# A change to a kernel

A Trainium2 kernel in raw Bass. Each change is traced through the code before it is run; then its result is given, and at the end why.

## The inputs

From the reference program:

~~~python
D_MODEL = 2048
BATCH = 1
SEQ = 256
DEPTH = 2
CHUNK = 64
EPS = 1e-6
A_BLOCK = 128
A_GROUPS = 4
A_WIDTH = D_MODEL // 2
A_GROUP_DIM = A_WIDTH // A_GROUPS
B_WINDOWS = (2, 4, 8, 16)
B_GROUPS = len(B_WINDOWS)
B_WIDTH = D_MODEL // 2
B_GROUP_DIM = B_WIDTH // B_GROUPS
EVEN_IN = 2 * A_WIDTH + B_WIDTH
EVEN_MIX = A_WIDTH + B_WIDTH
C_HEADS = 16
C_HEAD_DIM = 128
C_WIDTH = C_HEADS * C_HEAD_DIM
Q_BLOCK = 128
ODD_IN = 3 * C_WIDTH + C_HEADS
D_FF = 5632
CONV_WIDTH = 3
N_EVEN = (DEPTH + 1) // 2
N_ODD = DEPTH // 2
kernel_name = 'hybrid_gmlp_pool_fox_encoder'
_drawn_inputs = setup_inputs
def setup_inputs(seed: int = 0) -> dict:
    key = jax.random.key(seed)
    ks = jax.random.split(key, 20)
    f32 = jnp.float32
    def nrm(k, shape, scale):
        return jax.random.normal(k, shape, f32) * scale
    return {
        'x': nrm(ks[0], (BATCH, SEQ, D_MODEL), 1.0),
        'norm_mix_g': 1.0 + nrm(ks[1], (DEPTH, D_MODEL), 0.05),
        'norm_ffn_g': 1.0 + nrm(ks[2], (DEPTH, D_MODEL), 0.05),
        'final_norm_g': 1.0 + nrm(ks[3], (D_MODEL,), 0.05),
        'w_in_even': nrm(ks[4], (N_EVEN, D_MODEL, EVEN_IN), D_MODEL ** -0.5),
        'ln_v_g': 1.0 + nrm(ks[5], (N_EVEN, A_GROUPS, A_GROUP_DIM), 0.05),
        'ln_v_b': nrm(ks[6], (N_EVEN, A_GROUPS, A_GROUP_DIM), 0.02),
        'w_spatial': nrm(ks[7], (N_EVEN, A_GROUPS, A_BLOCK, A_BLOCK), A_BLOCK ** -0.5),
        'b_spatial': 1.0 + nrm(ks[8], (N_EVEN, A_GROUPS, A_BLOCK), 0.1),
        'w_pool': nrm(ks[9], (N_EVEN, B_GROUPS, B_GROUP_DIM, B_GROUP_DIM), B_GROUP_DIM ** -0.5),
        'pool_scale': 1.0 + nrm(ks[10], (N_EVEN, B_WIDTH), 0.1),
        'w_out_even': nrm(ks[11], (N_EVEN, EVEN_MIX, D_MODEL), EVEN_MIX ** -0.5),
        'w_in_odd': nrm(ks[12], (N_ODD, D_MODEL, ODD_IN), D_MODEL ** -0.5),
        'b_forget': jax.random.uniform(ks[13], (N_ODD, C_HEADS), f32, 1.0, 5.0),
        'w_out_odd': nrm(ks[14], (N_ODD, C_WIDTH, D_MODEL), C_WIDTH ** -0.5),
        'w_up': nrm(ks[15], (DEPTH, D_MODEL, 2 * D_FF), D_MODEL ** -0.5),
        'conv_w': nrm(ks[16], (DEPTH, CONV_WIDTH, 2 * D_FF), CONV_WIDTH ** -0.5),
        'conv_b': nrm(ks[17], (DEPTH, 2 * D_FF), 0.02),
        'w_down': nrm(ks[18], (DEPTH, D_FF, D_MODEL), D_FF ** -0.5),
    }
def setup_inputs(seed=0):
    import zlib
    import numpy as np
    out = dict(_drawn_inputs(seed))
    spreads = {}
    factors = {'ln_v_g': 3.074, 'ln_v_b': 7.312, 'conv_b': 3.409}
    for name, (base, spread) in spreads.items():
        noise = np.random.default_rng([zlib.crc32(name.encode()), seed]).standard_normal(out[name].shape)
        drawn = base * np.exp(spread * noise) if base else spread * noise
        out[name] = __import__('jax').numpy.asarray(drawn.astype(out[name].dtype))
    for name, factor in factors.items():
        out[name] = (out[name] * factor).astype(out[name].dtype)
    return out
~~~

## The kernel

This version passes the check below. Parts that the changes do not touch are left out, as marked.

~~~python
from contextlib import ExitStack
import concourse.bass as bass
from concourse import mybir
ALU = mybir.AluOpType
ACT = mybir.ActivationFunctionType
F32 = mybir.dt.float32
F32R = mybir.dt.float32r
AX_X = mybir.AxisListType.X
P = 128
RING = 4
LEAD = 3
PIECE = 2048
KC = 16
TOK = 256
# ... lines 15 to 20 left out
def build(nc, x_in, norm_mix_g, norm_ffn_g, final_norm_g, w_in_even, ln_v_g, ln_v_b, w_spatial,
          b_spatial, w_pool, pool_scale, w_out_even, w_in_odd, b_forget, w_out_odd, w_up, conv_w,
          conv_b, w_down, out, c_dram, x_dram):
    D = x_in.shape[2]
# ... lines 25 to 28 left out
    NG = FT // GROUP
    AW = D // 2
    AG = ln_v_g.shape[1]
    GD = AW // AG
    assert (D, FF, GD, HEADS) == (2048, 5632, 256, 16) and x_in.shape[1] == TOK
# ... lines 34 to 55 left out
    X_READY = [0, A_OUT0, A_FFN[0] + 4 * (NG - 2), A_OUT1, A_FFN[1] + 4 * (NG - 1)]
# ... lines 57 to 63 left out
    OUT = out[0].rearrange("(t p) d -> p t d", p=P)
    X_COLUMNS = x_dram.rearrange("n a t i c -> n i a t c")
    X_BLOCKS = x_dram.rearrange("n a t i (k j b) -> n j a (t i k) b", k=4, j=4)
    with ExitStack() as ctx:
        def sb(name, shape, dt=F32):
            return ctx.enter_context(nc.sbuf_tensor(name, shape, dt))
        def sem(name):
            return ctx.enter_context(nc.semaphore(name))
        psT = ctx.enter_context(nc.psum_tensor("ps_turned", [P, 4, 512], F32))
        psA = ctx.enter_context(nc.psum_tensor("ps_straight", [P, 4, 512], F32))
        x = sb("x", [P, 2, D])
# ... lines 75 to 90 left out
        rstd = small[:, 16:18]
# ... lines 92 to 115 left out
        bf = work[0:HEADS, 3456:3457]
        bias = work[:, 4096:4864].rearrange("p (h k) -> p h k", h=2)
        f_wl = work[0:HEADS, 2064:2320]
        fl = work[0:HEADS, 2320:2576]
        fe = work[0:HEADS, 2576:2832]
        f_xl = work[0:HEADS, 4864:5120]
        sums = work[0:32, 4480:4736]
        cneg = work[0:HEADS, 4096:4352]
        probs = work[:, 4864:5248]
        wf_raw = work[:, 4864:5120]
        q_rstdT = work[:, 5248:5504]
        final_g = work[:, 0:2048]
        xT = [work[:, c0:c0 + 1024].rearrange("p (k t) -> p k t", k=4) for c0 in (0, 1024, 2048, 4096)]
        blocks = [work[:, c0:c0 + 1024] for c0 in (0, 1024)]
# ... lines 130 to 136 stand in the diff
        s_rows = sem("rows_landed")
        s_conv = sem("conv_rows_landed")
        s_sp = sem("spatial_landed")
        s_bs = sem("spatial_bias_landed")
        s_wf = sem("forget_weights_landed")
        s_fg = sem("final_gain_landed")
        s_high = sem("high_ready")
        s_x_a = sem("first_half_of_x_chunk0_landed")
        s_raw_a = sem("first_half_of_piece0_landed")
        s_high_a = sem("first_half_of_piece0_high")
        s_turn_a = sem("first_half_of_chunk0_turned")
        s_turned_a = sem("first_half_of_chunk0_h_ready")
        s_low = sem("low_ready")
        s_used = sem("piece_used")
        s_const = sem("constants_ready")
        s_vec = sem("vectors_turned")
        s_cols = sem("columns_ready")
        s_spT = sem("spatial_turned")
        s_WT = sem("spatial_weights_ready")
        s_wp = sem("pool_product_done")
        s_turn = sem("x_turned")
        s_column = [sem(f"x_column_stored{i}") for i in range(2)]
        s_blocks = [sem(f"x_blocks_landed{i}") for i in range(2)]
        s_turn_hi = sem("turned_high")
        s_turned = sem("h_ready")
        s_sq = sem("squares_summed")
        s_ms = sem("mean_square_ready")
        s_sd = sem("root_ready")
        s_rstd = sem("rstd_ready")
        s_spare = sem("low_half_copied")
        s_added = sem("panel_added")
        s_xadd = sem("x_added")
        s_z = sem("z_ready")
        s_mu = sem("z_mean_ready")
        s_zsq = sem("z_squares")
        s_var = sem("z_var_ready")
        s_zsd = sem("z_root_ready")
        s_zn = sem("z_normed")
        s_p = sem("pooled")
# ... lines 176 to 220 left out
        s_final = sem("final_rstd_ready")
        s_fin0 = sem("vector_part_ready")
        s_fin1 = sem("scalar_part_ready")
        s_out = sem("out_stored")
# ... lines 225 to 236 left out
        def last_sums(n, c0, c1):
            return psA[:, 0, 0:256] if c0 else psT[:, n, c0:c1]
        block = ctx.enter_context(nc.Block())
        @block.sync
        def _(sp):
            def load(c, src, r=0):
                if not (isinstance(r, int) and c < RING):
                    sp.wait_ge(s_low, at(c - RING + 1, 12, r))
                kk = src.shape[1]
                sp.dma_start(raw[:, c % RING, :].rearrange("p (k n) -> p k n", k=kk), src)\
# ... lines 247 to 249 left out
            sp.dma_start(x[:, :, 0:256], X_IN[:, :, 0:256]).then_inc(s_x_a, 16)
            sp.dma_start(x[:, :, 256:512], X_IN[:, :, 256:512]).then_inc(s_x[0], 16)
            sp.dma_start(piece0[:, 0:2, :], src[:, 0:2, :]).then_inc(s_raw_a, 16)
            sp.dma_start(piece0[:, 2:4, :], src[:, 2:4, :]).then_inc(s_raw[0], 16)
            for q in range(1, 4):
                if q == 1:
                    load(N_V0 + 1, quad(W_IN0, 0, 3))
                sp.dma_start(x[:, :, 512 * q:512 * q + 512], X_IN[:, :, 512 * q:512 * q + 512]).then_inc(s_x[q], 16)
                if q < 3:
                    load(N_V0 + 1 + q, quad(W_IN0, 1, 1 + q))
            sp.dma_start(rows[32:64, :], norm_ffn_g.rearrange("l (m p) -> (l m) p", p=P)).then_inc(s_rows, 16)
            sp.dma_start(rows[64:72, :], pool_scale[0].rearrange("(m p) -> m p", p=P)).then_inc(s_rows, 16)
            sp.dma_start(rows[72:80, :], ln_v_g[0].rearrange("g (m p) -> (g m) p", p=P)).then_inc(s_rows, 16)
            sp.dma_start(rows[80:88, :], ln_v_b[0].rearrange("g (m p) -> (g m) p", p=P)).then_inc(s_rows, 16)
            for l in range(2):
                sp.dma_start(conv_rows[:, l, 0:3, :], conv_w[l].rearrange("j (m p) -> m j p", p=P)).then_inc(s_conv, 16)
                sp.dma_start(conv_rows[:, l, 3, :], conv_b[l].rearrange("(m p) -> m p", p=P)).then_inc(s_conv, 16)
            sp.dma_start(w_sp, w_spatial[0].rearrange("g t s -> t g s")).then_inc(s_sp, 16)
            sp.dma_start(bs, b_spatial[0:1, :, :].to_broadcast([P, AG, P])).then_inc(s_bs, 16)
# ... lines 269 to 279 left out
            for n, (c, q) in enumerate(OUT0_ORDER):
                load(N_OUT0 + n, quad(W_OUT0, q, c))
            def load_ffn(l):
                B = N_FFN[l]
                def panels(c, g, pair, r=0):
                    for j, first in enumerate((0, FF)):
                        for k in range(2):
                            col = value(sp, at(512 * g + 256 * pair + first, 512, r))
                            load(c + 2 * j + k, W_UP[l][:, 8 * k:8 * k + 8, bass.ds(col, 256)], r)
                def down(c, g, r=0):
                    row = value(sp, at(4 * g, 4, r))
# ... lines 291 to 295 left out
                with sp.Fori(0, NG - 2) as r:
# ... lines 297 to 301 left out
                if l == 0:
                    for n, (second, q) in enumerate(LAST0):
                        row = 4 * (NG - 2 + second)
                        load(B + 124 + n, W_DOWN[l][:, row:row + 4, 512 * q:512 * q + 512])
                else:
                    down(B + 124, NG - 2)
                    down(B + 128, NG - 1)
            load_ffn(0)
            def load_heads(r):
                first = N_MIX1 - 12
                col = value(sp, at(2 * D - 512, 512, r))
                for q in range(4):
                    load(first + q, W_IN1[:, 4 * q:4 * q + 4, bass.ds(col, 512)], r)
                for pair in range(2):
                    for j in range(2):
# ... lines 317 to 327 stand in the diff
                    sp.wait_ge(s_turn, 4 * 2 + n - 1)
                for j in range(4):
                    sp.dma_start(blocks[n % 2][32 * j:32 * j + 32, :].rearrange("p (m b) -> p m b", b=32),
# ... lines 331 to 359 stand in the diff
            pool.wait_ge(s_const, 1)
            pool.affine_select(out=ident[:, :], in_=ident[:, :], compare_op=ALU.not_equal, fill=1.0, base=0,
                               pattern=[[-1, P]], channel_multiplier=1).then_inc(s_const, 1)
            pool.memset(ones[:, :], 1.0).then_inc(s_const, 1)
            for t in range(15):
                last = pool.memset(inv_count[:, t:t + 1], 1.0 / (t + 1))
            last.then_inc(s_const, 1)
            pool.memset(causal[:, :], 0.0).then_inc(s_const, 1)
            pool.wait_ge(s_const, 5)
            pool.affine_select(out=causal[:, :], in_=causal[:, :], compare_op=ALU.is_ge, fill=MASKED, base=0,
                               pattern=[[-1, P]], channel_multiplier=1).then_inc(s_const, 1)
            pool.wait_ge(s_const, 6)
            pool.wait_ge(s_cq, 1)
            pool.dma_start(c_dram, cneg).then_inc(s_cd, 16)
# ... lines 374 to 390 left out
        def _(a):
            def fenced(ins, s, count):
                ins.then_inc(s, 1)
                a.wait_ge(s, count)
# ... lines 395 to 398 left out
            def high(c, r=0):
# ... lines 400 to 405 left out
                a.activation(wh[:, s, :], raw[:, s, :], ACT.Copy).then_inc(s_high, 1)
            def copy_low_half(q, slot, c, r=0, bank=None):
# ... lines 408 to 412 left out
                fenced(a.activation(spare, src, ACT.Copy), s_spare, at(q + 1, 4, r))
            def squares(s, n):
# ... lines 415 to 418 left out
                else:
                    a.wait_ge(s_xadd, X_READY[s] + n + 1)
# ... lines 421 to 425 left out
                    if t == 0:
                        link(ins)
                fenced(ins, s_sq, 4 * s + n + 1)
            def turned_high(s, n):
                if s == 0 and n == 0:
                    a.wait_ge(s_turn_a, 1)
                else:
                    a.wait_ge(s_turn, 4 * s + n + 1)
                for kk in range(4):
                    k = 4 * n + kk
                    if s == 0 and n == 0 and kk == 2:
                        a.wait_ge(s_turn, 1)
                    ins = a.activation(H[:, k, 0:TOK], turned_bank(s, n, kk),
# ... lines 439 to 444 stand in the diff
            a.dma_start(rows[0:32, :], norm_mix_g.rearrange("l (m p) -> (l m) p", p=P)).then_inc(s_gains, 16)
            a.wait_ge(s_const, 3)
            link(a.activation(small[:, 136:152], ones[:, 0:16], ACT.Square))
            a.wait_ge(s_cols, 1)
            turned_high(0, 0)
            a.wait_ge(s_raw[0], 16)
            a.activation(wh[:, 0, PIECE // 2:], raw[:, 0, PIECE // 2:], ACT.Copy).then_inc(s_high, 1)
            squares(0, 0)
            for n in range(1, 3):
                high(n)
                turned_high(0, n)
            def gelu_v(c):
                a.wait_ge(s_used, N_V0 + 7 + c)
                if c == 0:
                    a.wait_ge(s_rstd, 1)
                for t in range(2):
                    for g in range(2):
                        i = 4 * t + 2 * c + g
                        ins = a.activation(z[:, t, 512 * c + GD * g:512 * c + GD * g + GD],
                                           psA[:, 2 * c + t, GD * g:GD * g + GD], ACT.Gelu,
                                           scale=rstd[:, t:t + 1], accum_out=vsum[:, i:i + 1])
# ... lines 466 to 475 left out
            def pooled_high(j):
                a.wait_ge(s_p, j + 1)
                fenced(a.activation(Y[:, 2 * j:2 * j + 2, 0:TOK], pa[:, :, 16:], ACT.Copy), s_phi, j + 1)
            def yb_high(j):
                a.wait_ge(s_added, Q_WPOOL + j + 1)
                for m in range(2):
                    i = 2 * j + m
                    ins = a.activation(Y[:, 8 + i, 0:TOK], wp_sum[j % 2][:, m, :], ACT.Copy, scale=cols[:, 64 + i:65 + i])
# ... lines 484 to 487 left out
            def ya_high(j):
# ... lines 489 to 491 left out
                fenced(a.activation(Y[:, 2 * j:2 * j + 2, 0:TOK], ub, ACT.Copy), s_yahi, j + 1)
            for n in range(N_OUT0 + 16):
                k = n - N_OUT0
                if k in (6, 10, 14):
                    turned_high(1, k // 4 - 1)
# ... lines 497 to 501 left out
                if n == 2:
                    turned_high(0, 3)
# ... lines 504 to 532 left out
            def scale_last_tap(l, j, g, r=0):
# ... lines 534 to 537 left out
                for m in range(2):
                    i = at(2 * (j // 2) + m + 4 * g + FT * (j % 2), 4, r)
                    ins = a.activation(cc[j % 2][:, m, :], up[:, m, 2:], ACT.Identity,
                                       scale=taps[:, l, 2, bass.ds(i, 1)], bias=taps[:, l, 3, bass.ds(i, 1)])
# ... lines 542 to 546 left out
            def act_high(l, pair, g, free, r=0, to=0):
# ... lines 548 to 551 left out
                fenced(a.activation(Y[:, y:y + 2, 0:TOK], act, ACT.Copy), s_acthi, at(i + 1, 2, r))
            def ffn(l):
                B, Q, s = N_FFN[l], Q_FFN[l], 1 + 2 * l
                for k in range(8):
                    if k == 0:
                        squares(s, 3)
                    if k == 1:
                        root(s)
                        turned_high(s, 3)
# ... lines 561 to 590 left out
                for k in range(16):
                    if k == 15 and l == 0:
                        turned_high(2, 0)
# ... lines 594 to 598 left out
                    if l == 0 and k == 2:
                        a.wait_ge(s_yalo, 4)
                        a.dma_start(wf_raw.rearrange("p (k h) -> p k h", k=KC), W_IN1[:, :, 3 * D:3 * D + HEADS])\
                            .then_inc(s_wf, 16)
                        a.dma_start(bf, b_forget.rearrange("o h -> h o"), allow_slow_non_contiguous=True).then_inc(s_wf, 16)
                    if l == 0 and k == 10:
                        a.wait_ge(s_wf, 32)
                        twice = wf_raw.rearrange("p (k h) -> p k h", k=KC).unsqueeze(2).to_broadcast([P, KC, 2, HEADS])
                        fenced(a.activation(wf_split[:, :, 0:2 * HEADS].rearrange("p k (i h) -> p k i h", i=2), twice,
                                            ACT.Copy), s_wfs, 1)
                    if k in (2, 4, 6, 8):
                        scale_last_tap(l, k // 2 - 1, g)
                    if k in (3, 7):
                        silu(l, k // 4, g)
                    if k == 5:
                        act_high(l, 0, g, c - 5, to=1)
                    if k == 9:
                        act_high(l, 1, g, c - 5, to=1)
                    if k < 8 and k % 2:
                        copy_low_half(Q + 4 * g + k // 2, (k // 2) % 2, c + k)
                    if k == 10 and l == 1:
                        a.wait_ge(s_actlo, 4 * NG)
                        a.dma_start(final_g, final_norm_g.unsqueeze(0).to_broadcast([P, D])).then_inc(s_fg, 16)
# ... lines 622 to 627 stand in the diff
                a.wait_ge(s_mx, at(hh + 1, 4, r))
                a.activation(probs[:, 0:P], probs[:, 0:P], ACT.Exp, bias=nmax[:, 0:1], accum_out=rsum[:, 0:1])
                fenced(a.activation(probs[:, P:3 * P], probs[:, P:3 * P], ACT.Exp, bias=nmax[:, 1:2],
                                    accum_out=rsum[:, 1:2]), s_exp, at(hh + 1, 4, r))
            def head_scale(hh, r=0):
                a.wait_ge(s_inv, at(hh + 1, 4, r))
                a.activation(probs[:, 0:P], probs[:, 0:P], ACT.Copy, scale=rinv[:, 0:1])
                fenced(a.activation(probs[:, P:3 * P], probs[:, P:3 * P], ACT.Copy, scale=rinv[:, 1:2]), s_pr,
                       at(hh + 1, 4, r))
            def head_high(hh, bank, r=0):
                a.wait_ge(s_att, at(hh + 1, 4, r))
                fenced(a.activation(Y[:, bass.ds(at(hh, 4, r), 1), 0:TOK].rearrange("p a t -> p (a t)"), bank[:, 0:TOK],
                                    ACT.Copy), s_atthi, at(hh + 1, 4, r))
            def heads_of_group(first, r=0):
                c = N_MIX1 + 12 * first
                for k in range(12):
# ... lines 644 to 655 stand in the diff
                        a.wait_ge(s_fl, 1)
                        link(a.activation(fe, fe, ACT.Exp))
                        fenced(a.activation(fe, fe, ACT.Ln, bias=1.0), s_fe, 1)
                    if first and k in (0, 2, 4, 6):
                        head_high(hh - 4 + k // 2, psA[:, 3, :], r)
                    high(c + k + LEAD, r)
                    if k == 7:
                        a.wait_ge(s_used, at(c + (4 if first else 6), 12, r))
                        if first == 0:
                            a.wait_ge(s_rstd, 3)
                        if first:
                            a.wait_ge(s_att, at(hh, 4, r))
                        for t in range(2):
                            ins = a.activation(v[:, t, :], psA[:, t, :], ACT.Copy, scale=rstd[:, t:t + 1])
# ... lines 670 to 682 left out
            for k in range(16):
                if k in (0, 2, 4, 6):
                    head_high(12 + k // 2, {0: psA[:, 3, :], 2: psT[:, 1, :]}.get(k, psT[:, 3, :]))
                if k in (10, 12, 15):
                    turned_high(3, {10: 0, 12: 1, 15: 2}[k])
# ... lines 688 to 694 left out
            def begin_sums(n, c0, c1):
                a.wait_ge(s_xadd, A_FFN[1] + 4 * (NG - 2) + n + 1)
                if n == 0:
                    a.wait_ge(s_added, Q_FFN[1] + 4 * NG)
                if c0:
                    a.wait_ge(s_xlast, 1)
                a.activation(last_sums(n, c0, c1), x[:, 1, 512 * n + c0:512 * n + c1], ACT.Copy).then_inc(s_begun, 1)
            def square_of_sums(i, n, c0, c1, total):
                a.wait_ge(s_last, i + 1)
                fenced(a.activation(spare.rearrange("p m t -> p (m t)")[:, 0:c1 - c0], last_sums(n, c0, c1), ACT.Square,
                                    accum_out=total), s_sqlast, i + 1)
            def last_square(t, n):
                i = 4 * t + n
                a.wait_ge(s_xlast, i + 1)
                fenced(a.activation(spare.rearrange("p m t -> p (m t)"), x[:, t, 512 * n:512 * n + 512], ACT.Square,
                                    accum_out=ssq[:, t, n:n + 1]), s_sqlast, i + 1)
            def last_root(t):
                a.wait_ge(s_part, t + 1)
                fenced(a.activation(sd[:, t:t + 1], last_half if t else ssq[:, t, 3:4], ACT.Sqrt, bias=part[:, t:t + 1],
                                    scale=1.0 / D),
# ... lines 715 to 723 stand in the diff
            for n in range(4):
                last_square(0, n)
                if n == 0:
                    begin_sums(3, 256, 512)
            last_root(0)
            square_of_sums(4, 0, 0, 512, ssq[:, 1, 0:1])
            finish(0)
            for n in range(1, 3):
                square_of_sums(4 + n, n, 0, 512, ssq[:, 1, n:n + 1])
            square_of_sums(7, 3, 0, 256, ssq[:, 1, 3:4])
            square_of_sums(8, 3, 256, 512, last_half)
            last_root(1)
            finish(1)
        @block.vector
        def _(ve):
            def fenced(ins, s, count):
                ins.then_inc(s, 1)
                ve.wait_ge(s, count)
# ... lines 742 to 757 left out
            def per_token(ap, factor):
                return ve.tensor_tensor(ap, ap, factor.unsqueeze(1).to_broadcast([P, 2, TOK]), ALU.mult)
# ... lines 760 to 763 left out
            def turned_low(s, n):
                for kk in range(4):
                    k = 4 * n + kk
                    if kk % 2 == 0:
                        ve.wait_ge(s_turn_hi, 8 * s + 2 * n + kk // 2 + 1)
                    ins = ve.scalar_tensor_tensor(
                        out=H[:, k, TOK:], in0=turned_bank(s, n, kk),
                        scalar=cols[:, GAIN[s] + k:GAIN[s] + k + 1], in1=H[:, k, 0:TOK].bitcast(F32),
                        op0=ALU.mult, op1=ALU.subtract)
                    if s == 0 and n == 0 and kk == 1:
                        ins.then_inc(s_turned_a, 1)
                        ve.wait_ge(s_raw_a, 16)
                        fenced(ve.tensor_copy(wh[:, 0, 0:PIECE // 2], raw[:, 0, 0:PIECE // 2]), s_high_a, 1)
                fenced(ins, s_turned, 4 * s + n + 1)
# ... lines 778 to 788 left out
            def turn_within_blocks(n):
                ve.wait_ge(s_blocks[n % 2], 64 * (n // 2 + 1))
                ve.transpose(xT[2 + n % 2].rearrange("p k (g a) -> p k g a", a=32),
                             blocks[n % 2].rearrange("p (g k b) -> p k g b", g=8, k=4)).then_inc(s_turn, 1)
            def add_to_x(i, n, c, r=0, sums=None):
# ... lines 794 to 797 left out
                fenced(ins, s_xadd, at(i + 1, 4, r))
            def mean_square(s):
                ve.wait_ge(s_sq, 4 * s + 4)
                link(ve.tensor_reduce(ms, ssq, AX_X, ALU.add))
                fenced(ve.tensor_scalar(ms, ms, 1.0 / D, EPS, ALU.mult, ALU.add), s_ms, s + 1)
            def refined_rsqrt(out_, var, root_, y, t, last=None, count=1):
                link(ve.reciprocal(y, root_))
                link(ve.tensor_tensor(t, y, y, ALU.mult))
                link(ve.tensor_tensor(t, t, var, ALU.mult))
                link(ve.tensor_scalar(t, t, -0.5, 1.5, ALU.mult, ALU.add))
                ins = ve.tensor_tensor(out_, y, t, ALU.mult)
# ... lines 809 to 812 left out
            def rstd_columns(s):
                ve.wait_ge(s_sd, s + 1)
                refined_rsqrt(rstd, ms, sd, rr, nt, last=s_rstd, count=s + 1)
# ... lines 816 to 821 left out
            def spread_rstd():
                spread_over_rows(rstdT.rearrange("p (t n) -> p t n", t=2), rstd, 2)
            ve.wait_ge(s_vec, 1)
            fenced(ve.tensor_copy(cols[:, 0:32], psA[:, 2, 0:32]), s_cols, 1)
            turned_low(0, 0)
            for n in range(3):
                low(n)
                if n:
                    turned_low(0, n)
# ... lines 831 to 842 left out
            def pool_windows(j):
# ... lines 844 to 855 left out
                link(ve.tensor_tensor(pb[:, :, 16:15 + W], pa[:, :, 16:15 + W],
                                      inv_count[:, 0:W - 1].unsqueeze(1).to_broadcast([P, 2, W - 1]), ALU.mult))
                link(ve.scalar_tensor_tensor(out=pa[:, :, 16:], in0=pa[:, :, 16:], scalar=1.0 / W, in1=pp[:, :, 16:],
                                             op0=ALU.mult, op1=ALU.subtract))
                fenced(ve.tensor_tensor(pa[:, :, 16:15 + W], pb[:, :, 16:15 + W], pp[:, :, 16:15 + W], ALU.subtract),
                       s_p, j + 1)
            def yb_low(j):
                ve.wait_ge(s_ybhi, j + 1)
                for m in range(2):
                    i = 2 * j + m
                    ins = ve.scalar_tensor_tensor(out=Y[:, 8 + i, TOK:], in0=wp_sum[j % 2][:, m, :], scalar=cols[:, 64 + i:65 + i],
                                                  in1=Y[:, 8 + i, 0:TOK].bitcast(F32), op0=ALU.mult, op1=ALU.subtract)
# ... lines 868 to 871 left out
            def gate(j):
                ve.wait_ge(s_gate, 1)
                for m in range(2):
                    i = 2 * j + m
                    both = gt[:, m, :].rearrange("p (b t) -> p b t", b=2)
                    ins = ve.scalar_tensor_tensor(
                        out=both, in0=WTsum[:, j:j + 1, :].to_broadcast([P, 2, P]), scalar=cols[:, 80 + i:81 + i],
                        in1=bs[:, j:j + 1, :].to_broadcast([P, 2, P]), op0=ALU.mult, op1=ALU.add)
                    link(ins)
                for m in range(2):
                    i = 2 * j + m
                    link(ve.scalar_tensor_tensor(
                        out=gt[:, m, :], in0=psA[:, j, TOK * m:TOK * m + TOK],
                        scalar=cols[:, 72 + i:73 + i], in1=gt[:, m, :], op0=ALU.mult, op1=ALU.add))
                ve.wait_ge(s_gelu, j + 1)
                fenced(ve.tensor_tensor(ub, ub, gt, ALU.mult), s_ya, j + 1)
            for n in range(N_OUT0 + 16):
                k = n - N_OUT0
                if k in (6, 10, 14):
                    turned_low(1, k // 4 - 1)
# ... lines 892 to 897 left out
                if n == 2:
                    mean_square(0)
                    turned_low(0, 3)
# ... lines 901 to 908 left out
                if n == 7:
                    ve.wait_ge(s_z, 2)
                    fenced(ve.tensor_scalar(vmu, vsum, -1.0 / GD, None, ALU.mult), s_mu, 1)
                    spread_over_rows(WTsum, w_row, AG)
                if n == 9:
                    ve.wait_ge(s_zsq, 2)
                    fenced(ve.tensor_scalar(vvar, vsq, 1.0 / GD, EPS, ALU.mult, ALU.add), s_var, 1)
                if n == 11:
                    ve.wait_ge(s_zsd, 1)
                    refined_rsqrt(vrr, vvar, vsd, vrr, vnt)
                    for t in range(2):
                        for g in range(AG):
                            i, zg = 4 * t + g, z[:, t, GD * g:GD * g + GD]
                            ins = ve.tensor_scalar(zg, zg, vmu[:, i:i + 1], vrr[:, i:i + 1], ALU.add, ALU.mult)
# ... lines 923 to 938 left out
                if n in N_GATE:
                    j = N_GATE.index(n)
                    if j == 0:
                        fenced(ve.tensor_tensor(ub, gt, rstdT[:, :].unsqueeze(1).to_broadcast([P, 2, TOK]), ALU.mult),
# ... lines 943 to 954 left out
            def conv(l, j, g, r=0):
                q, c = 44 * l + 4 * g + j, cc[j % 2]
                ve.wait_ge(s_tap, at(q + 1, 4, r))
                for back in (1, 2):
                    for m in range(2):
                        i = at(2 * (j // 2) + m + 4 * g + FT * (j % 2), 4, r)
                        ins = ve.scalar_tensor_tensor(
                            out=c[:, m, :], in0=up[:, m, 2 - back:TOK + 2 - back],
                            scalar=taps[:, l, 2 - back, bass.ds(i, 1)], in1=c[:, m, :], op0=ALU.mult, op1=ALU.add)
# ... lines 964 to 966 left out
            def product(l, pair, g, r=0):
                i = 22 * l + 2 * g + pair
                ve.wait_ge(s_silu, at(i + 1, 2, r))
                fenced(ve.tensor_tensor(act, cc[0], cc[1], ALU.mult), s_act, at(i + 1, 2, r))
# ... lines 971 to 975 left out
            def ffn(l):
                B, s = N_FFN[l], 1 + 2 * l
                for k in range(8):
# ... lines 979 to 981 left out
                    if k == 1:
                        rstd_columns(s)
                        turned_low(s, 3)
# ... lines 985 to 1021 left out
                for k in range(16):
                    if k == 15 and l == 0:
                        turn_within_blocks(0)
                        turned_low(2, 0)
                    low(c + k + LEAD)
                    if k == 15 and l == 0:
                        turn_within_blocks(1)
                        add_to_x(X_READY[2] + 3, 3, c + k)
                        turned_low(2, 1)
# ... lines 1031 to 1049 left out
                    if l == 0 and k in (11, 12, 13):
                        add_to_x(X_READY[2] + k - 11, k - 11, c + k, sums=psT if k == 13 else None)
# ... lines 1052 to 1059 left out
            def head_logits(hh, bank, r=0):
# ... lines 1061 to 1070 left out
                fenced(ve.tensor_scalar(nmax, rmax, -1.0, None, ALU.mult), s_mx, at(hh + 1, 4, r))
# ... lines 1072 to 1080 left out
                        src = probs[32 * i:32 * i + 32, :].rearrange("p (n j b) -> p n j b", n=3, j=4)[:, :, j, :]
                        dst = probsT[32 * j:32 * j + 32, :].rearrange("p (n i b) -> p n i b", n=3, i=4)[:, :, i, :]
                        ins = ve.transpose(dst, src)
                fenced(ins, s_ptc, at(hh + 1, 4, r))
            def head_low(hh, bank, r=0):
                ve.wait_ge(s_atthi, at(hh + 1, 4, r))
                y = bass.ds(at(hh, 4, r), 1)
                fenced(ve.tensor_tensor(Y[:, y, TOK:].rearrange("p a t -> p (a t)"), bank[:, 0:TOK],
                                        Y[:, y, 0:TOK].rearrange("p a t -> p (a t)").bitcast(F32), ALU.subtract),
                       s_attlo, at(hh + 1, 4, r))
            def heads_of_group(first, r=0):
                c, hh = N_MIX1 + 12 * first, 4 * first
                for k in range(12):
                    if first == 0 and k == 0:
# ... lines 1095 to 1103 stand in the diff
                        head_low(hh - 4 + k // 2, psA[:, 3, :], r)
                    if k == 10:
                        head_blocks(hh, r)
# ... lines 1107 to 1113 stand in the diff
                        link(ve.tensor_tensor(fl, fl, rstdT[0:HEADS, :], ALU.mult))
                        link(ve.tensor_scalar(fl, fl, bf, None, ALU.add))
                        fenced(ve.scalar_tensor_tensor(out=fe, in0=fl, scalar=-1.0, in1=fl, op0=ALU.mult, op1=ALU.min),
                               s_fl, 1)
                        link(ve.tensor_scalar(fl, fl, 0.0, None, ALU.min))
                        ve.wait_ge(s_fe, 1)
                        link(ve.tensor_tensor_scan(sums[0:HEADS, :], fl, fe, 0.0, ALU.add, ALU.subtract))
                        for i in range(4):
                            src = sums.rearrange("p (t i b) -> p t i b", t=2, i=4)[:, :, i, :]
                            ve.transpose(cq[32 * i:32 * i + 32, :, :], src)
                        fenced(ve.tensor_scalar(cneg, sums[0:HEADS, :], -1.0, None, ALU.mult), s_cq, 1)
                    low(c + k + LEAD, r)
                    if h is not None:
                        head_inverse(h, r)
                    if first == 0 and k == 2:
                        spread_rstd()
                        link(ve.tensor_scalar(q_rstdT, rstdT[:, :], float(P) ** -0.5, None, ALU.mult))
# ... lines 1131 to 1139 left out
            for k in range(16):
# ... lines 1141 to 1146 left out
                if k in (10, 12, 15):
                    turned_low(3, {10: 0, 12: 1, 15: 2}[k])
# ... lines 1149 to 1158 left out
            def last_add(t, n):
# ... lines 1160 to 1165 left out
                ins = ve.tensor_tensor(scaled[:, t, 512 * n:512 * n + 512], xc, final_g[:, 512 * n:512 * n + 512], ALU.mult)
                if n == 3:
                    link(ins)
            def gain_times_sums(i, n, c0, c1):
                ve.wait_ge(s_sqlast, i + 1)
                fenced(ve.tensor_tensor(scaled[:, 1, 512 * n + c0:512 * n + c1], last_sums(n, c0, c1),
                                        final_g[:, 512 * n + c0:512 * n + c1], ALU.mult), s_scaled, i - 3)
            def early_mean_squares(t):
                early = 4 * t + 3 + t
                ve.wait_ge(s_sqlast, early)
                link(ve.tensor_reduce(part[:, t:t + 1], ssq[:, t, 0:3 + t], AX_X, ALU.add))
                fenced(ve.tensor_scalar(part[:, t:t + 1], part[:, t:t + 1], 1.0 / D, EPS, ALU.mult, ALU.add), s_part, t + 1)
            def finish(t):
                y, m, u = rr[:, t:t + 1], ms[:, t:t + 1], nt[:, t:t + 1]
                ve.wait_ge(s_sqlast, 4 + 5 * t)
                link(ve.tensor_scalar(m, last_half if t else ssq[:, t, 3:4], 1.0 / D, part[:, t:t + 1], ALU.mult, ALU.add))
                ve.wait_ge(s_sdlast, t + 1)
# ... lines 1183 to 1192 stand in the diff
                    early_mean_squares(0)
            gain_times_sums(4, 0, 0, 512)
            finish(0)
            for n in range(1, 3):
# ... lines 1197 to 1203 stand in the diff
            def turned_half(c, k, slot, acts, r=0, ps=psT):
                s = c % RING
                hi = wh[:, s, :].rearrange("p (k n) -> p k n", k=8)
                lo = wl[:, s, :].rearrange("p (k n) -> p k n", k=8)
                if k == 0:
                    pe.wait_ge(s_high, at(c + 1, 12, r))
                    wide_products(hi, k, slot, acts, False, ps)
                    pe.wait_ge(s_low, at(c + 1, 12, r))
                    ins = narrow_products(lo, k, slot, acts, False, ps)
                else:
                    pe.wait_ge(s_low, at(c + 1, 12, r))
                    narrow_products(lo, k, slot, acts, False, ps)
                    ins = wide_products(hi, k, slot, acts, False, ps)
                ins.then_inc(s_used, 1)
# ... lines 1218 to 1266 left out
            def transpose_x(s, n):
# ... lines 1268 to 1270 left out
                else:
                    pe.wait_ge(s_turned, 4 * s + n - 1)
                if s:
                    pe.wait_ge(s_xadd, X_READY[s] + n + 1)
# ... lines 1275 to 1287 left out
            def first_quad():
                hi = wh[:, 0, :].rearrange("p (k n) -> p k n", k=4)
                lo = wl[:, 0, :].rearrange("p (k n) -> p k n", k=4)
                for kk in range(4):
# ... lines 1292 to 1294 left out
                    if kk == 2:
                        pe.wait_ge(s_turned, 1)
# ... lines 1297 to 1312 left out
            for q in range(4):
                for c in range(2):
# ... lines 1315 to 1317 left out
                    else:
                        if c == 0:
                            pe.wait_ge(s_turned, q + 1)
# ... lines 1321 to 1361 left out
            for j in range(4):
# ... lines 1363 to 1369 left out
                if j == 1:
                    pe.wait_ge(s_zn, 1)
                    pe.wait_ge(s_added, Q_WPOOL + 4)
                    for g in range(AG):
                        for m in range(2):
                            for b in range(2):
                                c0 = TOK * m + P * b
                                ins = pe.matmul(psA[:, g, c0:c0 + P], z[:, b, GD * g + P * m:GD * g + P * m + P],
                                                WT[:, g, :], start=(c0 == 0), stop=True, skip_group_check=True)
                    ins.then_inc(s_gate, 1)
            for n, (c, q) in enumerate(OUT0_ORDER):
                if n in (0, 4):
                    pe.wait_ge(s_ya, 2 + n // 2)
                if c >= 2 and n % 4 == 0:
                    pe.wait_ge(s_xadd, A_OUT0 + c - 1)
# ... lines 1385 to 1392 left out
            def down(l, g, c, r=0):
                pe.wait_ge(s_actlo, at(22 * l + 2 * g + 2, 2, r))
                for n in range(4):
                    i = A_FFN[l] + 4 * g + n
                    pe.wait_ge(s_xadd, at(i - 1, 4, r))
                    straight_quad(c + n, n % 2, Y, 0, True, True, r)
            def last_two_down0(c):
                pe.wait_ge(s_actlo, 2 * NG - 2)
                for n, (second, q) in enumerate(LAST0):
                    if n == 0:
                        pe.wait_ge(s_xadd, X_READY[2] - 1)
                    if n == 1:
                        pe.wait_ge(s_xadd, X_READY[2])
# ... lines 1406 to 1409 left out
                    if n == 6:
                        pe.wait_ge(s_xadd, X_READY[2] + 2)
                    straight_quad(c + n, (0, 1, 0, 1)[q], Y, 4 * second, second == 0, second == 1,
                                  ps=psT if q == 2 else psA)
            def last_down(c):
                pe.wait_ge(s_actlo, 4 * NG)
                pe.wait_ge(s_added, Q_FFN[1] + 4 * NG)
                for n in range(4):
                    if n % 2 == 0:
                        pe.wait_ge(s_xadd, A_FFN[1] + 4 * (NG - 2) + 3 + n // 2)
# ... lines 1420 to 1430 left out
                for n, c0, c1 in ((0, 0, 512), (1, 0, 512), (2, 0, 512), (3, 0, 256), (3, 256, 512)):
                    bank, s = last_sums(n, c0, c1), (c + n) % RING
                    hi = wh[:, s, :].rearrange("p (k n) -> p k n", k=4)
                    lo = wl[:, s, :].rearrange("p (k n) -> p k n", k=4)
                    pe.wait_ge(s_begun, n + 1 + c0 // 256)
                    for kk in range(4):
                        pe.matmul(bank, Y[:, 4 + kk, P:TOK], hi[:, kk, c0:c1], start=False, stop=False,
                                  skip_group_check=True)
                        pe.matmul(bank, Y[:, 4 + kk, TOK + P:2 * TOK], hi[:, kk, c0:c1], start=False, stop=False,
                                  skip_group_check=True)
                    for kk in range(4):
                        ins = pe.matmul(bank, Y[:, 4 + kk, P:TOK], lo[:, kk, c0:c1], start=False, stop=(kk == 3),
                                        skip_group_check=True)
                    ins.then_inc(s_last, 1)
            def ffn(l):
                B, s = N_FFN[l], 1 + 2 * l
                for k in range(2):
                    pe.wait_ge(s_turned, 4 * s + 2 + 2 * k)
                    for j in range(4):
                        if k == 0:
                            pe.wait_ge(s_xadd, X_READY[s] + max(j + 1, 3))
# ... lines 1452 to 1485 left out
                          skip_group_check=True)
                pe.matmul(bank[:, P:TOK], v[:, 1, f:f + P], probsT[:, TOK:3 * P], start=False, stop=True,
                          skip_group_check=True).then_inc(s_att, 1)
            def forget_sums():
                pe.wait_ge(s_wfs, 2)
                pe.wait_ge(s_turned, 12)
                for k in range(KC):
                    ins = pe.matmul(psA[0:3 * HEADS, 2, :], wf_split[:, k, :], H[:, k, :], start=(k == 0),
                                    stop=(k == KC - 1))
                ins.then_inc(s_f, 1)
            SB, AB = psA[:, 2, :], psA[:, 3, :]
            def heads_of_group(first, r=0):
                c, hh = N_MIX1 + 12 * first, 4 * first
# ... lines 1499 to 1508 stand in the diff
                        else:
                            if j >= 2 and part == 0:
                                pe.wait_ge(s_added, Q_MIX1 + j - 1)
                            turned_half(c + k, part, j % 2, H)
                    elif k < 4:
                        if k == 0:
                            pe.wait_ge(s_vr, at(first, 1, r))
                        straight_quad(c + k, 0, H, 4 * k, k == 0, k == 3, r)
                    else:
                        j = (k - 4) // 2
                        if k % 2 == 0:
                            pe.wait_ge(s_added, at(Q_MIX1 + 4 * first + j - 1, 4, r))
                        turned_half(c + k, k % 2, j % 2, H, r)
# ... lines 1522 to 1532 left out
            for n, (c, q) in enumerate(OUT1_ORDER):
# ... lines 1534 to 1538 left out
                if c == 3 and q == 0:
                    pe.wait_ge(s_xadd, A_OUT1 + 2)
# ... lines 1541 to 1549 left out
def kernel(**inputs):
# ... lines 1551 to 1562 left out
    x_dram = nc.dram_tensor("x_columns", (4, 32, 2, 4, 512), F32, kind="Internal").ap()
# ... lines 1564 to 1566 left out
~~~

## The check

Each version is built for the chip and then run in the instruction-level simulator with its race detector on. The run must end, and the outputs must be finite and agree with the reference within bounds. A version can fail by a data race, a semaphore race, a deadlock, NaN or inf, wrong values, a read of memory that it has not written, or a refusal by the build. The simulator fills memory that was never written with NaN and refuses most reads of bytes that still belong to an earlier tile. The race detector takes semaphore waits and drains, with what follows from them, as order. Queue order serves between TensorE's matmuls and transposes, except in the row-tile case below; on another engine it does not order a compute instruction's write after an earlier compute instruction's read, whatever the distance. It also counts as data races, when nothing orders them, two engines on one PSUM bank and 32-partition quadrant, reads included; two matmuls from different row tiles of one tiling mode into one bank and quadrant; and two Pool instructions in which different Q7 cores both read or both write the same 16 partitions, the cores being counted from each operand's start partition. A wait on an engine's compute instruction covers its earlier compute instructions. Most reads of SBUF or PSUM bytes last written under another tensor's name are refused, padding included.

## Change 1, to the kernel above

~~~diff
--- before.py
+++ after.py
@@ -130,7 +130,9 @@
         scaled = raw[:, 0:2, :]
         part = small[:, 152:154]
         last_half = small[:, 154:155]
-        OUT_PARTS = [(0, 256), (256, 768), (768, 1408)]
+        LAST_HALF = D - 256
+        OUT_PARTS = [[(0, 256), (256, 768), (768, 1408)], [(0, 256), (256, 640), (LAST_HALF, D), (640, 1152)]]
+        SCALAR_PARTS = [[(1408, D)], [(1152, LAST_HALF)]]
         s_raw = [sem(f"raw_landed{i}") for i in range(RING)]
         s_x = [sem(f"x_landed{i}") for i in range(4)]
         s_gains = sem("mixer_gains_landed")
@@ -317,11 +319,6 @@
                         col = value(sp, at(256 * pair + D * j - 512, 512, r))
                         for k in range(2):
                             load(first + 4 + 4 * pair + 2 * j + k, W_IN1[:, 8 * k:8 * k + 8, bass.ds(col, 256)], r)
-            def store_column(n):
-                sp.wait_ge(s_xadd, X_READY[2] + n + 1)
-                for i in range(4):
-                    sp.dma_start(X_COLUMNS[n, i], x[32 * i:32 * i + 32, :, 512 * n:512 * n + 512])\
-                        .then_inc(s_column[n % 2], 16)
             def fetch_blocks(n):
                 sp.wait_ge(s_column[n % 2], 64 * (n // 2 + 1))
                 if n >= 2:
@@ -331,29 +328,18 @@
                                  X_BLOCKS[n, j]).then_inc(s_blocks[n % 2], 16)
             for n, (j, k) in enumerate(MIX1_FIRST):
                 load(N_MIX1 + n, quad(W_IN1, k, 8) if j == "v" else half(W_IN1, k, 256 * (j // 2) + D * (j % 2)))
-                if n == 2:
-                    store_column(0)
-                if n == 3:
-                    store_column(1)
-                    fetch_blocks(0)
-                if n == 4:
-                    store_column(2)
-                    fetch_blocks(1)
-                if n == 5:
-                    fetch_blocks(2)
-                if n == 6:
-                    store_column(3)
-                    fetch_blocks(3)
+                if 3 <= n < 7:
+                    fetch_blocks(n - 3)
             with sp.Fori(2, 5) as r:
                 load_heads(r)
             for n, (c, q) in enumerate(OUT1_ORDER):
                 load(N_OUT1 + n, quad(W_OUT1, q, c))
             load_ffn(1)
             for t in range(2):
-                for h, (c0, c1) in enumerate(OUT_PARTS):
-                    sp.wait_ge(s_fin0, len(OUT_PARTS) * t + h + 1)
+                for h, (c0, c1) in enumerate(OUT_PARTS[t]):
+                    sp.wait_ge(s_fin0, len(OUT_PARTS[0]) * t + h + 1)
                     sp.dma_start(OUT[:, t, c0:c1], scaled[:, t, c0:c1]).then_inc(s_out, 16)
-            sp.wait_ge(s_out, 2 * 16 * (len(OUT_PARTS) + 1))
+            sp.wait_ge(s_out, 16 * sum(len(OUT_PARTS[t]) + len(SCALAR_PARTS[t]) for t in range(2)))
         @block.gpsimd
         def _(pool):
             pool.memset(ident[:, :], 0.0).then_inc(s_const, 1)
@@ -439,6 +425,11 @@
                                        ACT.Copy, scale=cols[:, GAIN[s] + k:GAIN[s] + k + 1])
                     if kk % 2:
                         fenced(ins, s_turn_hi, 8 * s + 2 * n + kk // 2 + 1)
+            def store_column(n):
+                a.wait_ge(s_xadd, X_READY[2] + n + 1)
+                for i in range(4):
+                    a.dma_start(X_COLUMNS[n, i], x[32 * i:32 * i + 32, :, 512 * n:512 * n + 512])\
+                        .then_inc(s_column[n % 2], 16)
             def root(s):
                 a.wait_ge(s_ms, s + 1)
                 fenced(a.activation(sd, ms, ACT.Sqrt), s_sd, s + 1)
@@ -622,6 +613,7 @@
                     if l == 1 and k == 12:
                         link(a.activation(vsd, vvar, ACT.Sqrt))
                     if l == 0 and 12 <= k < 15:
+                        store_column(k - 12)
                         squares(2, k - 12)
             ffn(0)
             def head_exp(hh, r=0):
@@ -644,12 +636,13 @@
                     hh = 4 * first
                     if first == 0 and k == 0:
                         turned_high(2, 1)
+                        store_column(3)
                         squares(2, 3)
                     if first == 0 and k == 1:
                         root(2)
-                    if first == 0 and k in (2, 3):
-                        turned_high(2, k)
-                    if first == 0 and k == 5:
+                    if first == 0 and k in (2, 4):
+                        turned_high(2, 1 + k // 2)
+                    if first == 0 and k == 6:
                         a.wait_ge(s_f, 1)
                         a.activation(f_xl, psA[0:HEADS, 2, TOK:], ACT.Copy).then_inc(s_fT, 1)
                         fenced(a.activation(f_wl, psA[2 * HEADS:3 * HEADS, 2, 0:TOK], ACT.Copy), s_fT, 2)
@@ -715,9 +708,10 @@
                        s_sdlast, t + 1)
             def finish(t):
                 a.wait_ge(s_final, t + 1)
-                fenced(a.activation(scaled[:, t, 1408:D], scaled[:, t, 1408:D], ACT.Copy, scale=rstd[:, t:t + 1]),
-                       s_fin1, t + 1)
-                a.dma_start(OUT[:, t, 1408:D], scaled[:, t, 1408:D]).then_inc(s_out, 16)
+                for c0, c1 in SCALAR_PARTS[t]:
+                    fenced(a.activation(scaled[:, t, c0:c1], scaled[:, t, c0:c1], ACT.Copy, scale=rstd[:, t:t + 1]),
+                           s_fin1, t + 1)
+                    a.dma_start(OUT[:, t, c0:c1], scaled[:, t, c0:c1]).then_inc(s_out, 16)
             for n in range(3):
                 begin_sums(n, 0, 512)
             begin_sums(3, 0, 256)
@@ -1095,9 +1089,9 @@
                         mean_square(2)
                     if first == 0 and k == 1:
                         rstd_columns(2)
-                    if first == 0 and k in (2, 3):
-                        turn_within_blocks(k)
-                        turned_low(2, k)
+                    if first == 0 and k in (2, 4):
+                        turn_within_blocks(1 + k // 2)
+                        turned_low(2, 1 + k // 2)
                     if first and k in (0, 2, 4):
                         head_blocks(hh - 3 + k // 2, r)
                     if first and k in (0, 2, 4, 6):
@@ -1107,7 +1101,7 @@
                     h = hh - 2 + k // 2 if first and k in (1, 3) else hh + (k - 9) // 2 if k in (9, 11) else None
                     if h is not None:
                         head_logits(h, psA[:, 2, :], r)
-                    if first == 0 and k == 5:
+                    if first == 0 and k == 6:
                         ve.wait_ge(s_fT, 2)
                         link(ve.tensor_tensor(fl, psA[0:HEADS, 2, 0:TOK], f_xl, ALU.add))
                         link(ve.tensor_tensor(fl, fl, f_wl, ALU.add))
@@ -1183,10 +1177,15 @@
                 link(ve.reciprocal(y, sd[:, t:t + 1]))
                 link(ve.scalar_tensor_tensor(out=u, in0=y, scalar=m, in1=y, op0=ALU.mult, op1=ALU.mult))
                 link(ve.tensor_scalar(u, u, -0.5, 1.5, ALU.mult, ALU.add))
-                fenced(ve.tensor_tensor(rstd[:, t:t + 1], y, u, ALU.mult), s_final, t + 1)
-                for c0, c1 in OUT_PARTS:
+                for h, (c0, c1) in enumerate(OUT_PARTS[t]):
                     chunk = scaled[:, t, c0:c1]
-                    ve.tensor_scalar(chunk, chunk, rstd[:, t:t + 1], None, ALU.mult).then_inc(s_fin0, 1)
+                    if c0 == LAST_HALF:
+                        ve.scalar_tensor_tensor(out=chunk, in0=last_sums(3, 256, 512), scalar=rstd[:, t:t + 1],
+                                                in1=final_g[:, c0:c1], op0=ALU.mult, op1=ALU.mult).then_inc(s_fin0, 1)
+                    else:
+                        ve.tensor_scalar(chunk, chunk, y, u, ALU.mult, ALU.mult).then_inc(s_fin0, 1)
+                    if h == 0:
+                        fenced(ve.tensor_tensor(rstd[:, t:t + 1], y, u, ALU.mult), s_final, t + 1)
             for n in range(4):
                 last_add(0, n)
                 if n == 3:
@@ -1197,7 +1196,6 @@
                 gain_times_sums(4 + n, n, 0, 512)
             gain_times_sums(7, 3, 0, 256)
             early_mean_squares(1)
-            gain_times_sums(8, 3, 256, 512)
             finish(1)
         @block.tensor
         def _(pe):
@@ -1499,10 +1497,10 @@
                 for k in range(12):
                     if first == 0:
                         j, part = MIX1_FIRST[k]
-                        pe.wait_ge(s_turned, 9 + min(k, 1) if k < 4 else 12)
+                        pe.wait_ge(s_turned, (9, 10, 10, 10, 11, 12)[min(k, 5)])
                         if k == 0:
                             pe.wait_ge(s_xadd, X_READY[2] + 3)
-                        if k == 4:
+                        if k == 5:
                             forget_sums()
                         if j == "v":
                             straight_quad(c + k, 0, H, 4 * part, part == 0, part == 3)
~~~

### Trace

1. The hunks in order.
- Names: `LAST_HALF` = 1792, `OUT_PARTS` per `t`, `SCALAR_PARTS`.
- sync: `store_column` removed. `fetch_blocks(n - 3)` now follows loads 3 to 6. Output waits and the `s_out` total change.
- ScalarE: `store_column` defined there, called at k = 12, 13, 14 of the `l == 0` tail and at k = 0 of the first head group. It touches `x`, `x_dram`, `s_xadd`, `s_column`.
- ScalarE and VectorE: `turned_high`/`turned_low(2, 2)` and `(2, 3)` move to k = 2 and 4, the forget step to k = 6.
- ScalarE and VectorE finish: new column ranges, `y` and `u` used directly, and a direct read of `last_sums(3, 256, 512)` for t = 1.
- VectorE: `gain_times_sums(8, ...)` removed.
- TensorE: `s_turned` thresholds change, `forget_sums` at k = 5.

2. Output ranges. For t = 0, VectorE covers 0 to 1408 and ScalarE 1408 to 2048. For t = 1, VectorE covers 0 to 640, 1792 to 2048 and 640 to 1152; ScalarE covers 1152 to 1792. Both sets are disjoint and complete. `s_fin0` thresholds are 1 to 3 for t = 0, then 3·1 + h + 1 = 4 to 7, one VectorE increment each. `s_out` waits 16·(3 + 1 + 4 + 1) = 144, which is nine DMAs. The numbers agree.

3. Is `rstd` read before it is written? At h = 0 the first chunk uses `y` and `u`, `u` being made by a `link`ed instruction; then `rstd` is written and `fenced`. The `LAST_HALF` instruction is h = 2, after that fence. ScalarE waits on `s_final`. The operand count is legal: `scalar_tensor_tensor` takes one PSUM tensor (`psA[:, 0, 0:256]`), one SBUF tensor and a pointer scalar; `tensor_scalar` takes two fp32 pointer scalars.

4. Does the late PSUM read of bank psA 0 clash with ScalarE? `square_of_sums(8, 3, 256, 512, last_half)` reads that bank on ScalarE and raises `s_sqlast` to 9. `finish(1)` on VectorE starts with `ve.wait_ge(s_sqlast, 4 + 5 * t)` = 9, so that read is finished. Nothing printed later touches the bank. The removed `gain_times_sums(8)` wrote scaled columns 1792 to 2048 of t = 1, which the new instruction writes whole without reading them.

5. Can the head schedule deadlock? sync load n = 5 precedes `fetch_blocks(2)`, which needs `s_turn` 8 + 2 - 1 = 9; load n = 6 precedes `fetch_blocks(3)`, needing 10. `turn_within_blocks(2)` and `(3)` are at VectorE k = 2 and 4. A load of piece c needs `s_low` at c - 3; load N_MIX1 + 6 needs N_MIX1 + 3, met by lows issued by the end of the tail. TensorE waits 9, 10, 10, 10, 11, 12 for k = 0 to 5, each supplied by turned_low(2, 0), (2, 1), (2, 2) and (2, 3), and the `s_f` consumer moves to k = 6 behind `forget_sums` at k = 5. `MIX1_FIRST` is left out, so which chunk of H each piece reads cannot be checked; no cycle appears in the printed lines.

6. The removed sync block and the waits that went with it. Before, the sync queue ran `store_column(0)`, `store_column(1)`, `fetch_blocks(0)`, then `store_column(2)`. `fetch_blocks(0)` begins with `sp.wait_ge(s_column[n % 2], 64 * (n // 2 + 1))`, that is `s_column[0]` at 64. So column 2, which also increments `s_column[0]`, was issued only after all four DMAs of column 0 had completed. Likewise column 3 followed `fetch_blocks(1)`.

7. After: ScalarE issues `store_column(0)` at k = 12 and `store_column(2)` at k = 14, each as four DMAs of +16 on `s_column[0]`. Its only wait is `a.wait_ge(s_xadd, X_READY[2] + n + 1)`. Is there another path ordering column 2 after column 0's completion?
- `squares(2, 0)` and `squares(2, 1)` lie between; they read `x` and wait on `s_xadd`. Their fences concern ScalarE's own instructions, not DMAs.
- The `s_xadd` increment for column 2 comes from VectorE at k = 13 (`add_to_x(X_READY[2] + k - 11, ...)`). VectorE's first wait that depends on the fetch is `turn_within_blocks(0)` at k = 15, on `s_blocks[0]`. That is later, so it gives no order.
- ScalarE's `high` at k = 14 needs a piece near N_MIX1 + 1. On sync that load stands before `fetch_blocks(0)`, which follows load n = 3. No order arises from that side either.

8. So `fetch_blocks(0)` on sync waits for 64 on `s_column[0]` while up to eight DMAs with total 128 may be in flight. The wait can be met by part of column 0 plus part of column 2. The Trainium skill's DMA page says exactly this: two DMAs in flight sharing one semaphore let early completions of the later one fill the count, and DMAs through the same queue do not complete in order. Could sync have passed its wait before column 2 is issued? Nothing makes it: ScalarE never waits on `s_column` or anything downstream of `fetch_blocks(0)` before k = 14. The wait and the later increments are unordered.

9. Column 3 against column 1, both on `s_column[1]`: `store_column(3)` needs `X_READY[2] + 4`, from `add_to_x(X_READY[2] + 3, 3, ...)` at VectorE k = 15, which follows `turn_within_blocks(1)`. That one waits `s_blocks[1]`, hence the fetch of block 1 and `s_column[1]` at 64. This pair stays ordered, so only the even pair is broken.

10. Weighing: the shared semaphore `s_column[0]` has a wait for 64 that increments from column 2 can meet. This is in the order structure on every schedule. A consequence would be an unproven read of `x_dram` column 0, but the primary fault is the semaphore. The finish changes close. The forecast is a semaphore race at `fetch_blocks(0)`.

Verdict before the run: it fails with a semaphore race (chance of passing: 6 in 100).

### Result

The version failed with a semaphore race.

~~~text
SemaphoreRace: Activation (I-1543) increments semaphore 130:x_column_stored0 from 64 to 80 and is not ordered after SP (I-312)'s wait for it >= 64, which can be met by Activation (I-1516) (incremented it to 16), Activation (I-1517) (incremented it to 32), Activation (I-1518) (incremented it to 48), Activation (I-1519) (incremented it to 64) and also by Activation (I-1517) (incremented it to 32), Activation (I-1518) (incremented it to 48), Activation (I-1519) (incremented it to 64) and this update: on hardware the wait may pass after either.
~~~

## Trying a fix

Step 8 found it: I-312 is `fetch_blocks(0)`'s wait for 64, I-1516 to I-1519 are column 0's stores, and I-1543, making 80, belongs to `store_column(2)`. One semaphore per column removes the foreign increments without adding a ScalarE wait; it also covers columns 1 and 3.

~~~diff
--- before.py
+++ after.py
@@ -158,5 +158,5 @@
         s_wp = sem("pool_product_done")
         s_turn = sem("x_turned")
-        s_column = [sem(f"x_column_stored{i}") for i in range(2)]
+        s_column = [sem(f"x_column_stored{i}") for i in range(4)]
         s_blocks = [sem(f"x_blocks_landed{i}") for i in range(2)]
         s_turn_hi = sem("turned_high")
@@ -321,5 +321,5 @@
                             load(first + 4 + 4 * pair + 2 * j + k, W_IN1[:, 8 * k:8 * k + 8, bass.ds(col, 256)], r)
             def fetch_blocks(n):
-                sp.wait_ge(s_column[n % 2], 64 * (n // 2 + 1))
+                sp.wait_ge(s_column[n], 64)
                 if n >= 2:
                     sp.wait_ge(s_turn, 4 * 2 + n - 1)
@@ -430,5 +430,5 @@
                 for i in range(4):
                     a.dma_start(X_COLUMNS[n, i], x[32 * i:32 * i + 32, :, 512 * n:512 * n + 512])\
-                        .then_inc(s_column[n % 2], 16)
+                        .then_inc(s_column[n], 16)
             def root(s):
                 a.wait_ge(s_ms, s + 1)
~~~

Each column's four DMAs raise their own semaphore by 64, exactly what its fetch waits for, so no other store can meet that wait. The buffers stay guarded by `s_turn` and `s_blocks`. Two more semaphores are needed; number 130 of 256 suggests room, though left-out allocations are uncounted. A later fault in the moved head steps or the finish may have been hidden, but the printed waits look sound. Chance of passing: 88 in 100.

The patched version passed the check.

The run confirms that four semaphores satisfy the check with the stores still on ScalarE; the patched version was not run on a chip. The patch cures the fault: each count of 64 now belongs to one column. It adds no wait, takes back no part of the change, and costs two more semaphores. Its three hunks work together and were not tested singly.

## Why change 1 failed

The deciding rule is in the message, and the Trainium skill's DMA page agrees: two DMAs in flight on one semaphore let the later one's early completions fill the count, and completion is not FIFO per issuing engine. Before the change, sync's program order protected these lines: the wait in `fetch_blocks(0)` stood before `store_column(2)`. On a chip (not run), `fetch_blocks(0)` could read part of `x_dram` column 0 before it landed, which harms the result.

The trace in hindsight. Steps 6, 7 and 8 decide the case and hold: the order that sync gave is gone, and nothing that replaces it orders column 2's increments after the fetch's wait or after column 0's increments. Step 7 rests partly on left-out lines of the tail; the message settles that doubt for `s_column[0]`. Step 5 left `MIX1_FIRST` open; the pass of the patched version, which keeps that schedule, settles it for the simulator. Step 9's order for columns 1 and 3 was not tested separately, since the message names the even pair and the patch splits all four. The finish of steps 2 to 4 stands unchanged in the patched version.

To carry over. When DMA stores move from the queue that also waits on their shared semaphore to another engine's queue, check that each later increment is still ordered after the earlier wait, or after the increments which that wait counts, or that the later transfers raise another semaphore. Transfers that one wait counts in full may share a semaphore, as the four DMAs of a column do.
